# A change to a kernel

A Trainium2 kernel in raw Bass. Each change is traced through the code before it is run; then its result is given, and at the end why.

## The inputs

From the reference program:

~~~python
D_MODEL = 1024
BATCH = 1
SEQ = 256
DEPTH = 2
N_META = 16
GRID_W = 64
GLA_HEADS = 4
GLA_DK = 64
GLA_DV = 128
GLA_KEY = GLA_HEADS * GLA_DK
GLA_VAL = GLA_HEADS * GLA_DV
GLA_RANK = 16
GLA_TAU = 16.0
CHUNK = 64
ATT_HEADS = 8
ATT_KV_HEADS = 2
HEAD_DIM = 64
ATT_Q = ATT_HEADS * HEAD_DIM
ATT_KV = ATT_KV_HEADS * HEAD_DIM
Q_BLOCK = 128
ROPE_THETA = 10000.0
D_FF = 2816
EPS = 1e-6
IN_SIZES = (GLA_KEY, GLA_KEY, GLA_VAL, GLA_VAL, GLA_RANK, GLA_RANK,
            ATT_Q, ATT_KV, ATT_KV, D_MODEL, D_MODEL)
D_IN = sum(IN_SIZES)
SPLIT_POINTS = tuple(int(s) for s in np.cumsum(IN_SIZES)[:-1])
POOL_WINDOWS = (2, 4, 8, 16)
N_POOL_GROUPS = len(POOL_WINDOWS)
POOL_GROUP_DIM = D_MODEL // 8
POOL_DIM = N_POOL_GROUPS * POOL_GROUP_DIM
N_HEADS = D_MODEL // 128
QK_NOPE = 64
QK_ROPE = 32
V_DIM = 64
Q_LORA = 384
KV_LORA = 256
ATTN_DIM = N_HEADS * V_DIM
D_FF_2 = 4 * D_MODEL
N_MOD = 6
IN_SPLITS = (POOL_DIM, Q_LORA, KV_LORA, QK_ROPE, D_MODEL, D_MODEL)
def setup_inputs(seed=0):
    out = dict(first_inputs(seed))
    for name, value in second_inputs(seed + 1).items():
        if name != "x":
            out[name + "_2"] = value
    return out
def setup_inputs(seed=0):
    import zlib
    import numpy as np
    out = dict(_drawn_inputs(seed))
    spreads = {}
    factors = {'gla_b2': 3.128,
     'gla_gn': 6.023,
     'q_norm': 8.0,
     'k_norm': 8.0,
     'b_merge': 8.0,
     'final_norm': 2.754,
     'ln1_g_2': 8.0,
     'ln2_g_2': 4.576,
     'b_ada_2': 2.669,
     'q_norm_g_2': 8.0,
     'kv_norm_g_2': 8.0,
     'pool_scale_2': 8.0,
     'final_g_2': 2.82}
    for name, (base, spread) in spreads.items():
        noise = np.random.default_rng([zlib.crc32(name.encode()), seed]).standard_normal(out[name].shape)
        drawn = base * np.exp(spread * noise) if base else spread * noise
        out[name] = __import__('jax').numpy.asarray(drawn.astype(out[name].dtype))
    for name, factor in factors.items():
        out[name] = (out[name] * factor).astype(out[name].dtype)
    return out
~~~

## The kernel

This version passes the check below. Parts that the changes do not touch are left out, as marked.

~~~python
from contextlib import ExitStack
import numpy as np
import concourse.bass as bass
from concourse import mybir
F32 = mybir.dt.float32
F32R = mybir.dt.float32r
I32 = mybir.dt.int32
ACT = mybir.ActivationFunctionType
ALU = mybir.AluOpType
AX = mybir.AxisListType.X
P = 128
L = 2
D = 1024
KD = D // P
# ... lines 15 to 18 left out
FF = 2816
FG = FF // 256
# ... lines 21 to 23 left out
CHUNKS = [(0, 0, META)] + [(1 + i // 2, 64 * (i % 2), CHUNK) for i in range(4)]
CHUNK_COL = [0, 16, 80, 144, 208]
# ... lines 26 to 28 left out
MH, NOPE, ROPE, VD = 8, 64, 32, 64
QK = NOPE + ROPE
QL, KVL = 384, 256
# ... lines 32 to 50 left out
C_ID, C_ONE, C_INV, C_EPS = 0, 128, 256, 257
# ... lines 52 to 59 left out
C_MASK = C_R32 + 32
C_CNT = C_MASK + 384
C_ALL = C_CNT + 64
V_GAIN, V_BM, V_GN, V_QN, V_KN, V1_ALL = 0, 24, 40, 44, 45, 46
V_LN1, V_LN2, V_QG, V_KVG, V_PS, V2_ALL = 0, 8, 16, 19, 21, 25
G_FN, G_FG, G_C, G_ALL = 0, 8, 16, 24
class Event:
    def __init__(self, line, value):
        self.line, self.value = line, value
class Counts:
    def __init__(self, nc, ctx):
        self.nc = nc
        self.engine = {"pe": nc.tensor, "act": nc.scalar, "dve": nc.vector, "pool": nc.gpsimd, "sp": nc.sync}
# ... lines 73 to 80 stand in the diff
        self.seen = {}
        self.loop = None
        self.made = []
    def done(self, line, ins, by=1):
        ins.then_inc(self.sem[line], by)
        self.count[line] += by
        e = Event(line, self.count[line])
        self.made.append(e)
        return e
    def need(self, engine, *events):
        want = {}
        for e in events:
            if e is None:
                continue
            if isinstance(e, (list, tuple)):
                for x in e:
                    if x is not None:
                        want[x.line] = max(want.get(x.line, 0), x.value)
            else:
                want[e.line] = max(want.get(e.line, 0), e.value)
        for line, value in want.items():
            if self.seen.get((engine, line), 0) >= value:
                continue
# ... lines 104 to 111 stand in the diff
        body(0)
        mid = dict(self.count)
# ... lines 114 to 122 left out
        for e in self.made:
            e.value += (n - 3) * stride[e.line]
        for k in self.count:
            self.count[k] += (n - 3) * stride[k]
        body(n - 1)
# ... lines 128 to 135 stand in the diff
    with ExitStack() as ctx:
        place = [nc.sbuf_base, nc.sbuf_top]
        def sb(name, shape, dt=F32):
            at = (place[0] + 63) // 64 * 64
            place[0] = at + 4 * int(np.prod(shape[1:]))
            assert place[0] <= place[1], (name, place)
            return nc.alloc_sbuf_tensor_at(name, shape, dt, offset=at)
        ct = Counts(nc, ctx)
        done, need = ct.done, ct.need
        pe, act, dve, pool, sp = nc.tensor, nc.scalar, nc.vector, nc.gpsimd, nc.sync
        bank = [ctx.enter_context(nc.psum_tensor(f"bank{i}", [P, 512], F32)) for i in range(8)]
        bank_free = [None] * 8
        x = sb("x", [P, KD, T])
        xn_hi = sb("xn_hi", [P, KD, T], F32R)
        xn_lo = sb("xn_lo", [P, KD, T], F32R)
# ... lines 151 to 159 left out
        cst = sb("cst", [P, C_ALL])
# ... lines 161 to 163 left out
        ident = cst[:, C_ID:C_ID + P]
        ones = cst[:, C_ONE:C_ONE + P]
        eps = cst[:, C_EPS:C_EPS + 1]
        def A(ins):
            return done("act", ins)
        def V(ins):
            return done("dve", ins)
        def M(ins):
            return done("pe", ins)
        def G(ins):
            return done("pool", ins)
        def evacuated(b, *events):
            bank_free[b] = list(events)
        class Stream:
            landed = [None, None]
            split_of = [None] * 4
            unit_free = [None] * 4
            raw_users = [[], []]
        S = Stream()
# ... lines 183 to 187 left out
        def split(pair, u):
            if pair is None or pair.width[u] == 0:
                return
            slot, w = u // 2, pair.width[u]
            at = pair.width[2 * slot] if u % 2 else 0
            src = raw[slot][:, at:at + w]
            need("act", S.landed[slot], S.unit_free[u])
            a = A(act.activation(w_hi[u][:, 0:w], src, ACT.Copy))
            need("dve", S.landed[slot], S.unit_free[u], a)
            v = V(dve.tensor_tensor(w_lo[u][:, 0:w], src, w_hi[u][:, 0:w].bitcast(F32), ALU.subtract))
            S.split_of[u] = [a, v]
            S.raw_users[slot] += [v]
        class Pair:
            def __init__(self, src, width, work, post, lead=None):
                self.src, self.width, self.work, self.post, self.lead = src, width, work, post, lead
        def load_pair(pair):
            for slot in (0, 1):
                if pair.src[slot] is not None:
# ... lines 206 to 224 stand in the diff
                elif cur.work[u] is not None and not (lead and u == cur.lead[0] + 1):
# ... lines 226 to 238 stand in the diff
            return pe.matmul(o, wl, xh, start=False, stop=last)
# ... lines 240 to 247 left out
        def load_log_table():
            act.add_instruction(mybir.InstLoadActFuncSet(name=nc.get_next_instruction_name(), act_func_set_id=LN_EXP_SET))
# ... lines 250 to 253 left out
        full_free = [[], []]
# ... lines 255 to 312 left out
        def split_rows(hi, lo, src, *waits):
            need("act", *waits)
            a = A(act.activation(hi, src, ACT.Copy))
            need("dve", a, *waits)
            v = V(dve.tensor_tensor(lo, src, hi.bitcast(F32), ALU.subtract))
            return [a, v]
        def feature_tile(b, rows, n, k_tiles, xh, xl, ready, col=0, step=P, off=0, ps_rows=None):
# ... lines 320 to 328 left out
        def side_by_side(u0, n, xh, xl, ready):
            def work():
                need("pe", S.split_of[u0], S.split_of[u0 + 1], bank_free[0], bank_free[1])
                for k in range(KD):
                    need("pe", ready[k])
                    for b in range(2):
                        s = slice(k * P, (k + 1) * P)
                        m = product(bank[b][:, 0:n], w_hi[u0 + b][:, s], w_lo[u0 + b][:, s], xh[:, k, 0:n], xl[:, k, 0:n],
                                    k == 0, k == KD - 1)
                        if k == KD - 1:
                            S.unit_free[u0 + b] = M(m)
            return u0, work
# ... lines 341 to 359 left out
        N = SEQ
# ... lines 361 to 364 left out
        place[0] = place[1] - 16 * N - 64
        angle = sb("angle", [96, N])
        turns = sb("turns", [96, N])
        rest = sb("rest", [96, N])
        posi = sb("posi", [96, N], I32)
        place[0] = block_start
# ... lines 371 to 399 left out
        ahead = first_pair(0)
# ... lines 401 to 411 left out
        split(ahead, 0)
        split(ahead, 1)
        need("act", angles)
# ... lines 415 to 420 stand in the diff
            att = [sb(f"att{i}", [P, T]) for i in range(4)]
            msk = sb("msk", [P, 2, T], I32)
            shared_start = place[0]
            h_hi = sb("h_hi", [P, KF, T], F32R)
# ... lines 425 to 430 stand in the diff
            vtok = sb("vtok", [P, 3, 512])
# ... lines 432 to 445 left out
            reused = place[0]
# ... lines 447 to 449 left out
            end_la = place[0]
# ... lines 451 to 457 stand in the diff
            w2c = sb("w2c", [33, 512])
            lrT = sb("lrT", [33, T])
            place[0] = reused
# ... lines 461 to 466 left out
            e_rest = done("vec", sp.dma_start(msk[:, :, :], masks.rearrange("p (d t) -> p d t", d=2)), 16)
            need("pool", e_rest)
            def layer1(l):
                fresh_layer()
                small = done("vec", act.dma_start(v1[:, :], vec1[l]), 16)
# ... lines 472 to 479 stand in the diff
                    o = acc[:, bass.ds(j * 512, 512)]
                    need("dve", ada["landed"])
                    for i in range(4):
                        w, c = ada_raw[:, i * 512:(i + 1) * 512], c_act[:, 4 * f + i:4 * f + i + 1]
                        if i == 0:
                            v = V(dve.tensor_scalar(o, w, c, None, ALU.mult))
                        else:
                            v = V(dve.scalar_tensor_tensor(out=o, in0=w, scalar=c, in1=o, op0=ALU.mult, op1=ALU.add))
                        need("dve", v)
                    ada["used"] = v
# ... lines 490 to 494 left out
                def gate_up(f, i):
# ... lines 496 to 498 left out
                    def gated(j):
                        def post(m):
# ... lines 501 to 503 left out
                            need("dve", m, g, full_free[j])
                            v = V(dve.tensor_tensor(full[:, j, :], gate[:, j, :], bank[2 + j][:, 0:T], ALU.mult))
                            gate_free[j] = v
# ... lines 507 to 520 stand in the diff
                HK = KF // 2
                def down(f, g):
                    o = W1_FFN[f] + FG * 2 * GU_W
                    src = [w1_src(o, DN_W, 2 * DN_W, g), w1_src(o + DN_W, DN_W, 2 * DN_W, g)]
                    def part(half, j):
# ... lines 526 to 537 left out
                    def add(j):
                        def post(m):
                            xk = x[:, bass.ds(2 * g + j, 1), :]
                            need("dve", m)
                            v = V(dve.scalar_tensor_tensor(out=xk, in0=bank[4 + j][:, 0:T].rearrange("p (a t) -> p a t", a=1),
                                                           scalar=0.5, in1=xk, op0=ALU.mult, op1=ALU.add))
                            evacuated(4 + j, v)
                            add_squares(xk.rearrange("p a t -> p (a t)"), v, TA)
                        return post
                    return Pair(src, [1408] * 4, [part(0, 0), part(0, 1), part(1, 0), part(1, 1)], [None, None, add(0), add(1)])
# ... lines 548 to 573 stand in the diff
                    return w1_src(W1_MIX + 2048 * c, 2048)
                def copy_to(dst, b, key, scale=1.0, bias=None):
                    def post(m):
                        need("act", m)
                        if bias is None:
                            e = A(act.activation(dst, bank[b][:, 0:T], ACT.Copy, scale=scale))
# ... lines 580 to 586 left out
                def token_tiles(bs, cols, width=P):
                    def work(wh, wl):
                        for t, (c0, n) in enumerate(TILES):
# ... lines 590 to 592 left out
                            for k in range(KD):
                                need("pe", xn_ready[k])
                                s = slice(k * width, (k + 1) * width)
                                cs = slice(c0, c0 + n)
# ... lines 597 to 607 left out
                def vb_out(m):
                    need("act", m)
                    for t, (c0, n) in enumerate(TILES):
                        e = A(act.activation(vb[0:n, t, :], bank[1][0:n, t * P:(t + 1) * P], ACT.Copy))
                    evacuated(1, e)
                    ev["vb"] = e
# ... lines 614 to 622 stand in the diff
                def log_gates():
                    need("pe", ev["lr"], bank_free[4])
                    for k in range(KD):
                        need("pe", xn_ready[k])
                        ks = slice(32 * k, 32 * k + 32)
                        m = product(bank[4][0:32, 0:T], lr_hi[:, ks], lr_lo[:, ks], xn_hi[:, k, :], xn_lo[:, k, :], k == 0, k == KD - 1)
# ... lines 629 to 903 left out
                def merged_a(ms, bs):
                    def post(m):
                        for mt, b in zip(ms, bs):
                            need("dve", m, ev["sig", 0])
                            v = V(dve.tensor_tensor(gates[:, mt, :], gates[:, mt, :], bank[b][:, 0:T], ALU.mult))
                            evacuated(b, v)
                            ev["ya", mt] = v
                    return post
                def merged_b(ms, bs):
                    def post(m):
                        for mt, b in zip(ms, bs):
                            need("dve", m, ev["ya", mt], ev["sig", 1])
                            v = V(dve.tensor_tensor(gates[:, 8 + mt, :], gates[:, 8 + mt, :], bank[b][:, 0:T], ALU.mult))
                            evacuated(b, v)
                            need("dve", v)
                            v = V(dve.tensor_tensor(gates[:, mt, :], gates[:, mt, :], gates[:, 8 + mt, :], ALU.add))
                            y_ready[mt] = split_rows(y_hi[:, mt, :], y_lo[:, mt, :], gates[:, mt, :], v, xn_free[0])
                    return post
                def mixed_out(mt, b):
                    def post(m):
# ... lines 924 to 928 left out
                def last_gate(m):
                    gate_out(15, 1)(m)
                    xn_free[0] = m
                    gates_sigmoid(0)
                def gates_sigmoid(half):
                    g = gates[:, 8 * half:8 * half + 8, :]
                    need("act", ev["g", 15])
# ... lines 936 to 941 stand in the diff
                                works + [None] * (4 - n), posts + [None] * (4 - n), lead)
                def ytile(b):
                    return feature_tile(b, P, T, KD, y_hi, y_lo, y_ready)
                ab, cd = [0, 1], [2, 3]
                pairs = [
# ... lines 947 to 957 left out
                for i in range(3):
                    pairs.append(pair(10 + 2 * i, [xtile(j % 2) for j in range(4)],
                                      [gate_out(2 + 4 * i + j, j % 2) for j in range(4)]))
                def of_a(bs):
                    return half_tiles(bs, a_hi, a_lo, a_ready)
# ... lines 963 to 969 stand in the diff
                                  [merged_b([4, 5], ab), merged_b([6, 7], cd), mixed_out(0, 0), mixed_out(1, 1)],
                                  side_by_side(2, T, y_hi, y_lo, y_ready)))
                pairs.append(pair(22, [ytile(2), ytile(3), ytile(0), ytile(1)], [mixed_out(2 + j, (2 + j) % 4) for j in range(4)]))
                pairs.append(pair(24, [ytile(2), ytile(3)], [mixed_out(6, 2), mixed_out(7, 3)]))
# ... lines 974 to 976 left out
                def reduce_ada(f):
                    need("pe", ada["used"], bank_free[0])
                    for j in range(48):
                        m = pe.matmul(bank[0][:, j:j + 1], acc[:, j * P:(j + 1) * P], ones[:, 0:1], start=True, stop=True)
                    m = M(m)
                    need("dve", m)
                    mod = mod_all[:, bass.ds(l, 1), :]
# ... lines 984 to 989 stand in the diff
                everything(["act", "dve"])
                sides = [(1, 4, log_gates()), (5, 34, gla()), (8, 38, attention())]
                for i, p in enumerate(pairs):
                    run_pair(p, pairs[i + 1] if i + 1 < len(pairs) else gate_up(1, 0), sides, at=4 * i, lead=p.lead is not None)
                xn_free[0] = S.unit_free[1]
# ... lines 995 to 1006 stand in the diff
        normalise(TB, vg[:, G_FN:G_FN + 8], into=lambda k, v: add_square_on_pe(k, TB, 6, v))
        keep_sumsq(TB, 6)
        place[0] = block_start
# ... lines 1010 to 1015 left out
        place[0] = shared_start
        gates2 = sb("gates2", [P, 16, N])
# ... lines 1018 to 1022 left out
        cq = sb("cq", [P, 3, N])
        ckv = sb("ckv", [P, 2, N])
        cq_hi = sb("cq_hi", [P, 3, N], F32R)
        cq_lo = sb("cq_lo", [P, 3, N], F32R)
        ckv_hi = sb("ckv_hi", [P, 2, N], F32R)
        ckv_lo = sb("ckv_lo", [P, 2, N], F32R)
        k_rot = sb("k_rot", [96, N])
        q_all = sb("q_all", [96, MH, N])
        k_all = sb("k_all", [96, MH, N])
        v_tok = sb("v_tok", [P, 2, 512])
        r_tmp = sb("r_tmp", [96, 2, N])
        scores = sb("scores", [P, 2, 3 * P])
        pt2 = sb("pt2", [P, 2, 3 * P])
        stat2 = sb("stat2", [P, 32])
# ... lines 1037 to 1044 stand in the diff
            small = done("vec", act.dma_start(v2[:, :], vec2[l]), 16)
            def w2_src(off, w, step=0, i=0):
                return weights[:, bass.ds(off + i * step + W2_AT + l * W2_ALL, w)]
            def block_pair(c, works, posts, widths, lead=None):
                n = len(works)
                return Pair([w2_src(M2_OFF[c], M2_WIDTH[c]), w2_src(M2_OFF[c + 1], M2_WIDTH[c + 1]) if widths[2] else None],
                            widths, works + [None] * (4 - n), posts + [None] * (4 - n), lead)
            ev = {}
            cq_ready, ckv_ready, p_ready, pw_ready, a2_ready, y_ready = [None] * 3, [None] * 2, [None] * 4, [None] * 4, [None] * 4, [None] * KD
            def xtile(b, rows=P, ps_rows=None, step=P):
                return feature_tile(b, rows, N, KD, xn_hi, xn_lo, xn_ready, ps_rows=ps_rows, step=step)
            def keep(dst, b, key, rows=slice(0, P), then=None):
                def post(m):
                    need("act", m)
                    ev[key] = A(act.activation(dst, bank[b][rows, 0:N], ACT.Copy))
                    evacuated(b, ev[key])
                    if then is not None:
                        then()
                return post
            def low_rank_norm(src, n_k, width, g0, hi, lo, ready, keys, b=7):
                need("dve", [ev[k] for k in keys], sq_free[1])
                for k in range(n_k):
                    dst = sq2 if k == 0 else gate[:, 0, :]
                    need("dve", gate_free2[0] if k else None)
                    v = V(dve.tensor_tensor(dst[:, 0:N], src[:, k, :], src[:, k, :], ALU.mult))
                    if k:
# ... lines 1071 to 1076 stand in the diff
                r = inverse_root(gate[:, 1, 0:N], bank[b][:, 0:N], 1.0 / width, m, gate_free2[0])
                evacuated(b, r)
# ... lines 1079 to 1085 left out
            def k_rope():
                need("pe", ev["krope"], bank_free[6], bank_free[7])
                pe.matmul(bank[6][RP, 0:N], cst[0:32, C_ID:C_ID + 32], k_rot[0:32, :], start=True, stop=True)
                m = M(pe.matmul(bank[7][RP, 0:N], cst[0:32, C_R32:C_R32 + 32], k_rot[0:32, :], start=True, stop=True))
                need("dve", m, r_free[0])
                v = V(dve.tensor_tensor(r_tmp[RP, 0, :], bank[7][RP, 0:N], sin2[RP, :], ALU.mult))
                evacuated(7, v)
                w = V(dve.tensor_tensor(k_rot[RP, :], bank[6][RP, 0:N], cos2[RP, :], ALU.mult))
                evacuated(6, w)
                need("dve", w)
                v = V(dve.tensor_tensor(k_rot[RP, :], k_rot[RP, :], r_tmp[RP, 0, :], ALU.add))
                r_free[0] = v
                need("act", v)
# ... lines 1099 to 1104 stand in the diff
                    need("pool", ev["pool", g])
                    cur = u_pool[:, g, :]
                    s, i = 1, 0
                    while s < w:
# ... lines 1109 to 1111 left out
                        cur, s, i = dst, 2 * s, 1 - i
# ... lines 1113 to 1133 left out
            def queries_out(h0, bs):
                def post(m):
                    need("act", m)
                    for j in range(4):
                        e = A(act.activation(q_all[:, h0 + j, :], bank[bs[j]][0:QK, 0:N], ACT.Copy))
# ... lines 1139 to 1147 stand in the diff
                    need("dve", m, r_free[0])
                    for i in range(2):
                        v = V(dve.tensor_tensor(r_tmp[RP, i, :], bank[7][RP, i * N:(i + 1) * N], sin2[RP, :], ALU.mult))
                        w = V(dve.tensor_tensor(q_all[RP, h + i, :], q_all[RP, h + i, :], cos2[RP, :], ALU.mult))
                    evacuated(7, v)
# ... lines 1153 to 1159 stand in the diff
                    need("pe", bank_free[b])
                    for k in range(2):
                        need("pe", ckv_ready[k])
                        s = slice((2 * h + k) * 64, (2 * h + k + 1) * 64)
                        m = product(bank[b][0:64, N * (h % 2):N * (h % 2) + N], wh[:, s], wl[:, s], ckv_hi[:, k, :], ckv_lo[:, k, :],
# ... lines 1165 to 1172 left out
            def values(wh, wl):
                for t in range(2):
                    need("pe", bank_free[t])
                    cs = slice(t * P, (t + 1) * P)
# ... lines 1177 to 1182 left out
            def values_out(m):
                need("act", m)
                for t in range(2):
                    e = A(act.activation(v_tok[:, t, :], bank[t][:, :], ACT.Copy))
                    evacuated(t, e)
                ev["v"] = e
# ... lines 1189 to 1236 stand in the diff
                def post(m):
                    need("act", m)
                    ev["pool", g] = A(act.activation(u_pool[:, g, META:T], bank[b][:, 0:N], ACT.Copy))
                    evacuated(b, ev["pool", g])
                return post
# ... lines 1242 to 1256 left out
            def half_tiles(bs, xh, xl, ready):
                def work(wh, wl):
                    for j, b in enumerate(bs):
                        need("pe", bank_free[b])
                        for k in range(4):
                            need("pe", ready[k])
                            s = slice((4 * j + k) * P, (4 * j + k + 1) * P)
                            m = product(bank[b][:, 0:N], wh[:, s], wl[:, s], xh[:, k, :], xl[:, k, :], k == 0, k == 3)
                    return m
                return work
# ... lines 1267 to 1273 stand in the diff
                return post
# ... lines 1275 to 1281 stand in the diff
                        v = V(dve.tensor_tensor(gates2[:, mt, :], gates2[:, mt, :], gates2[:, 8 + mt, :], ALU.add))
                        y_ready[mt] = split_rows(xn_hi[:, mt, TN], xn_lo[:, mt, TN], gates2[:, mt, :], v, xn_free[0])
                return post
            def residual(mt, b, g):
                def post(m):
                    need("dve", m)
                    v = V(dve.scalar_tensor_tensor(out=x[:, mt, TB], in0=bank[b][:, 0:N], scalar=mod[:, g + mt:g + mt + 1],
                                                   in1=x[:, mt, TB], op0=ALU.mult, op1=ALU.add))
# ... lines 1290 to 1299 stand in the diff
                return half_tiles(bs, pw_hi, pw_lo, pw_ready)
            def of_a(bs):
                return half_tiles(bs, a2_hi, a2_lo, a2_ready)
            def ytile(b):
                return feature_tile(b, P, N, KD, xn_hi, xn_lo, y_ready)
# ... lines 1305 to 1315 stand in the diff
                           [1024, 1024, 1152, 1152]),
                block_pair(6, [keys, values, xtile(2), xtile(3)],
                           [keys_out, values_out, gate2_out(0, 2), gate2_out(1, 3)], K4),
            ]
            for i in range(3):
                pairs.append(block_pair(8 + 2 * i, [xtile(j) for j in range(4)], [gate2_out(2 + 4 * i + j, j) for j in range(4)], K4))
# ... lines 1322 to 1332 stand in the diff
                    def post(m):
                        q = j % 2
                        need("dve", m, full_free[q])
                        v = V(dve.tensor_scalar(full[:, q, 0:N], bank[j][:, 0:N], 0.0, None, ALU.max))
                        evacuated(j, v)
                        need("dve", v)
# ... lines 1339 to 1352 stand in the diff
            def ff2(g, half):
                def part(c, j):
                    def work(wh, wl):
                        b = 4 + j
                        if half == 0 and c == 0:
# ... lines 1358 to 1365 left out
                def add(j):
                    def post(m):
# ... lines 1368 to 1383 left out
            need("dve", v, small)
            for i, (g, sc) in enumerate(((V_LN1, 8), (V_LN2, 32))):
                v = V(dve.scalar_tensor_tensor(out=gain[:, i, :], in0=mod[:, sc:sc + 8], scalar=1.0, in1=v2[:, g:g + 8],
# ... lines 1387 to 1401 stand in the diff
            normalise(TB, gain[:, 1, :], mod[:, 24:32])
            clear_sumsq()
            ct.repeat(8, lambda i: run_pair(ff1(i), ff2(0, 0) if isinstance(i, int) and i == 7 else ff1(i + 1),
                                           lead=isinstance(i, int) and i == 0))
            def last_step(g):
                run_pair(ff2(g, 0), ff2(g, 1))
                last = isinstance(g, int) and g == 3
                if last:
                    load_log_table()
# ... lines 1411 to 1417 stand in the diff
        normalise(TB, vg[:, G_FG:G_FG + 8], into=lambda k, v: (
            need("sp", v), sp.dma_start(out[:, k, :], x[:, k, TB]).then_inc(ct.out_sem, 16)))
        sp.wait_ge(ct.out_sem, 16 * KD)
# ... lines 1421 to 1473 left out
    which = (d // 32) * 16 + d % 16
# ... lines 1475 to 1554 left out
~~~

## The check

Each version is built for the chip and then run in the instruction-level simulator with its race detector on. The run must end, and the outputs must be finite and agree with the reference within bounds. A version can fail by a data race, a semaphore race, a deadlock, NaN or inf, wrong values, a read of memory that it has not written, or a refusal by the build. The simulator fills memory that was never written with NaN and refuses most reads of bytes that still belong to an earlier tile.

## Change 1, to the kernel above

~~~diff
--- before.py
+++ after.py
@@ -73,8 +73,6 @@
         lines = ["pe", "act", "dve", "pool", "rawA", "rawB", "small", "vec", "ada"]
         self.sem = {n: ctx.enter_context(nc.semaphore(f"{n}_done")) for n in lines}
         self.out_sem = ctx.enter_context(nc.semaphore("out_done"))
-        self.layer = 0
-        self.kept = {}
         self.reset()
     def reset(self):
         self.count = {n: 0 for n in self.sem}
@@ -104,8 +102,6 @@
             self.seen[engine, line] = value
             if self.loop and value > self.loop["base"][line]:
                 value = value + self.loop["reg"] * self.loop["stride"][line]
-            if line in self.kept:
-                value = value + self.layer * self.kept[line]
             self.engine[engine].wait_ge(self.sem[line], value)
     def repeat(self, n, body):
         base = dict(self.count)
@@ -128,8 +124,7 @@
     def new_layer(self):
         self.nc.all_engine_barrier()
         for n in self.sem:
-            if n not in self.kept:
-                self.nc.gpsimd.sem_clear(self.sem[n])
+            self.nc.gpsimd.sem_clear(self.sem[n])
         self.nc.all_engine_barrier()
         self.reset()
 def program(nc, x0, weights, w2cat, lr_w, vec1, vec2, vecg, ada_w, b_ada, pos, const, masks, out):
@@ -206,19 +201,18 @@
                     load(slot, pair.src[slot])
         def start(pair):
             load_pair(pair)
-            for u in range(3):
+            for u in range(4):
                 split(pair, u)
         def finish(chains):
             for g in chains:
                 for _ in g:
                     pass
-        def run_pair(cur, nxt, sides=(), at=0, extra=None, lead=False):
-            split(cur, 3)
+        def run_pair(cur, nxt, sides=(), at=0, aside=None, lead=False):
             if nxt is not None:
                 load_pair(nxt)
+            if aside is not None:
+                aside[0]()
             for u in range(4):
-                if u:
-                    split(nxt, u - 1)
                 finish([g for _, end, g in sides if end == at + u])
                 if lead and u == cur.lead[0]:
                     cur.lead[1]()
@@ -226,13 +220,17 @@
                     need("pe", S.split_of[u])
                     w = cur.width[u]
                     S.unit_free[u] = M(cur.work[u](w_hi[u][:, 0:w], w_lo[u][:, 0:w]))
+                rest = None
                 if cur.work[u] is not None and cur.post[u] is not None:
-                    cur.post[u](S.unit_free[u])
-                if extra is not None and u == 2:
-                    extra()
+                    rest = cur.post[u](S.unit_free[u])
                 for begin, _, g in sides:
                     if at + u >= begin:
                         next(g, None)
+                split(nxt, u)
+                if rest is not None:
+                    rest()
+                if aside is not None and u == 3:
+                    aside[1]()
         def product(o, wh, wl, xh, xl, first, last):
             pe.matmul(o, wh, xh, start=first, stop=False)
             pe.matmul(o, wh, xl, start=False, stop=False)
@@ -415,6 +413,7 @@
         A(act.activation(sin2[RP, :], angle[RP, :], ACT.Sin))
         A(act.activation(cos2[RP, :], rest[RP, :], ACT.Sin))
         split(ahead, 2)
+        split(ahead, 3)
         if True:
             v1 = sb("v1", [P, V1_ALL])
             bada = sb("bada", [P, 48])
@@ -425,6 +424,7 @@
             h_lo = sb("h_lo", [P, KF, T], F32R)
             acc = sb("acc", [P, ADA_N])
             ada_raw = sb("ada_raw", [P, 2048])
+            ffn_end = place[0]
             place[0] = shared_start
             qa = sb("qa", [P, 2, T])
             ka = sb("ka", [P, 2, T])
@@ -451,7 +451,7 @@
             place[0] = reused
             a_hi = sb("a_hi", [P, 4, T], F32R)
             a_lo = sb("a_lo", [P, 4, T], F32R)
-            place[0] = reused = max(place[0], end_la)
+            place[0] = reused = max(place[0], end_la, ffn_end)
             lr_raw = sb("lr_raw", [P, 256])
             lr_hi = sb("lr_hi", [P, 256], F32R)
             lr_lo = sb("lr_lo", [P, 256], F32R)
@@ -472,8 +472,8 @@
                 small = done("vec", act.dma_start(bada[:, :], b_ada[l]), 16)
                 ada = {"landed": None, "used": None}
                 def ada_load(f, j):
-                    need("pool", ada["used"])
-                    ada["landed"] = done("ada", pool.dma_start(
+                    need("sp", ada["used"])
+                    ada["landed"] = done("ada", sp.dma_start(
                         ada_raw[:, :], ada_w[l, :, bass.ds((f * 12 + j) * 2048, 2048)] if not isinstance(j, int)
                         else ada_w[l, :, (f * 12 + j) * 2048:(f * 12 + j + 1) * 2048]), 16)
                 def ada_piece(f, j):
@@ -507,14 +507,12 @@
                             evacuated(2 + j, v)
                             hh, hl = h_hi[:, bass.ds(2 * i + j, 1), :], h_lo[:, bass.ds(2 * i + j, 1), :]
                             fj = full[:, j:j + 1, :]
-                            need("act", v)
-                            a = A(act.activation(hh, fj, ACT.Copy))
-                            need("dve", a)
-                            v = V(dve.tensor_tensor(hl, fj, hh.bitcast(F32), ALU.subtract))
-                            full_free[j] = [a, v]
-                            if j == 0:
-                                h_ready[0] = h_ready[1]
-                            h_ready[1] = [a, v]
+                            def rest():
+                                full_free[j] = split_rows(hh, hl, fj, v)
+                                if j == 0:
+                                    h_ready[0] = h_ready[1]
+                                h_ready[1] = full_free[j]
+                            return rest
                         return post
                     return Pair(src, [1024] * 4, work, [None, None, gated(0), gated(1)], side_by_side(0, T, xn_hi, xn_lo, xn_ready))
                 h_ready = [None, None]
@@ -548,26 +546,22 @@
                 def ffn(f, gain, nxt, gain_ready=None):
                     normalise(TA, gain, gain_ready=gain_ready)
                     clear_sumsq()
-                    ada_load(f, 0)
                     def step(i):
                         last = isinstance(i, int) and i == FG - 1
-                        def extra():
-                            ada_piece(f, i)
-                            ada_load(f, i + 1)
-                        run_pair(gate_up(f, i), down(f, 0) if last else gate_up(f, i + 1), extra=extra,
+                        run_pair(gate_up(f, i), down(f, 0) if last else gate_up(f, i + 1),
+                                 aside=(lambda: ada_load(f, i), lambda: ada_piece(f, i)),
                                  lead=isinstance(i, int) and i == 0)
                     ct.repeat(FG, step)
                     xn_free[0] = S.unit_free[3]
                     def dstep(g):
                         last = isinstance(g, int) and g == 3
                         if last:
+                            ada_piece(f, FG)
                             if f == 0:
                                 split_low_rank()
                             load_log_table()
                         run_pair(down(f, g), nxt if last else down(f, g + 1))
-                    ada_piece(f, 11)
-                    if f == 0:
-                        load_low_rank()
+                    ada_load(f, FG)
                     ct.repeat(4, dstep)
                 a_ready, b_ready, y_ready = [None] * 4, [None] * 4, [None] * KD
                 def mix_src(c):
@@ -614,9 +608,8 @@
                 def gate_out(j, b):
                     return copy_to(gates[:, j, :], b, ("g", j), bias=v1[:, V_BM + j:V_BM + j + 1])
                 def load_low_rank():
-                    need("act", ada["used"])
-                    done("vec", act.dma_start(lr_raw[:, :], lr_w[l]), 16)
-                    ev["lr_landed"] = done("vec", act.dma_start(w2c[:, :], w2cat[l]), 16)
+                    done("small", act.dma_start(lr_raw[:, :], lr_w[l]), 16)
+                    ev["lr_landed"] = done("small", act.dma_start(w2c[:, :], w2cat[l]), 16)
                 def split_low_rank():
                     ev["lr"] = split_rows(lr_hi[:, :], lr_lo[:, :], lr_raw[:, :], ev["lr_landed"])
                     ev["lr"].append(V(dve.memset(lrT[32:33, :], 1.0)))
@@ -936,6 +929,9 @@
                     ev["sig", half] = A(act.activation(g, g, ACT.Sigmoid))
                     if half:
                         load_log_table()
+                def first_merged(m):
+                    merged_a([0, 1], [0, 1])(m)
+                    gates_sigmoid(1)
                 def pair(c, works, posts, lead=None):
                     n = len(works)
                     return Pair([mix_src(c), mix_src(c + 1) if n == 4 else None], [1024] * n + [0] * (4 - n),
@@ -963,7 +959,7 @@
                 def of_b(bs):
                     return half_tiles(bs, b_hi, b_lo, b_ready)
                 pairs.append(pair(16, [xtile(0), xtile(1), of_a(ab), of_a(cd)],
-                                  [gate_out(14, 0), last_gate, lambda m: (merged_a([0, 1], ab)(m), gates_sigmoid(1)), merged_a([2, 3], cd)]))
+                                  [gate_out(14, 0), last_gate, first_merged, merged_a([2, 3], cd)]))
                 pairs.append(pair(18, [of_a(ab), of_a(cd), of_b(ab), of_b(cd)],
                                   [merged_a([4, 5], ab), merged_a([6, 7], cd), merged_b([0, 1], ab), merged_b([2, 3], cd)]))
                 pairs.append(pair(20, [of_b(ab), of_b(cd), ytile(0), ytile(1)],
@@ -984,6 +980,7 @@
                     v = V(dve.tensor_tensor(mod, bank[0][:, 0:48].rearrange("p (a n) -> p a n", a=1),
                                             bada[:, :].rearrange("p (a n) -> p a n", a=1) if f == 0 else mod, ALU.add))
                     evacuated(0, v)
+                load_low_rank()
                 ffn(0, v1[:, V_GAIN:V_GAIN + 8], pairs[0], small)
                 normalise(TA, v1[:, V_GAIN + 8:V_GAIN + 16], meanwhile=lambda: reduce_ada(0))
                 clear_sumsq()
@@ -995,12 +992,9 @@
                 everything(["act", "dve", "pool"])
                 ffn(1, v1[:, V_GAIN + 16:V_GAIN + 24], first_pair((l + 1) * W1_ALL))
                 reduce_ada(1)
-            ct.kept = {"ada": 16 * 24}
             ct.new_layer()
             with nc.Fori(0, L) as l:
-                ct.layer = l
                 layer1(l)
-                assert ct.count["ada"] == ct.kept["ada"]
                 ct.new_layer()
         TN = slice(0, N)
         fresh_layer()
@@ -1037,8 +1031,6 @@
         a2_hi = sb("a2_hi", [P, 4, N], F32R)
         a2_lo = sb("a2_lo", [P, 4, N], F32R)
         pw_hi, pw_lo = p_hi, p_lo
-        ct.kept = {}
-        ct.sem.pop("ada")
         ct.new_layer()
         def layer2(l):
             fresh_layer()
@@ -1071,6 +1063,7 @@
                         need("dve", v)
                         v = V(dve.tensor_tensor(sq2[:, 0:N], sq2[:, 0:N], gate[:, 0, 0:N], ALU.add))
                         need("dve", v)
+                yield
                 need("pe", v, bank_free[b])
                 m = M(pe.matmul(bank[b][:, 0:N], ones, sq2[:, 0:N], start=True, stop=True))
                 sq_free[1] = m
@@ -1099,6 +1092,7 @@
                 for h in range(MH):
                     e = A(act.activation(k_all[RP, h, :], k_rot[RP, :], ACT.Copy))
                 ev["kr"] = e
+                yield
             r_free = [None]
             def pooling():
                 for g, w in enumerate(POOL_W):
@@ -1139,9 +1133,9 @@
                         evacuated(bs[j], e)
                     ev["q", h0] = e
                 return post
-            def q_rope(h0):
-                for j in range(0, 4, 2):
-                    h = h0 + j
+            def q_rope():
+                for h in range(0, MH, 2):
+                    h0 = h - h % 4
                     need("pe", ev["q", h0], bank_free[7])
                     m = M(pe.matmul(bank[7][RP, 0:2 * N], cst[RP, C_R32:C_R32 + 32],
                                     q_all[RP, h:h + 2, :].rearrange("p h n -> p (h n)"), start=True, stop=True))
@@ -1153,7 +1147,8 @@
                     need("dve", w)
                     v = V(dve.tensor_tensor(q_all[RP, h:h + 2, :], q_all[RP, h:h + 2, :], r_tmp[RP, :, :], ALU.add))
                     r_free[0] = v
-                ev["qr", h0] = v
+                    ev["qr", h0] = v
+                    yield
             def keys(wh, wl):
                 for h in range(MH):
                     b = h // 2
@@ -1189,48 +1184,59 @@
             def attention2():
                 scale = QK ** -0.5
                 p_free, t_free = [None, None], [None, None]
-                for h in range(MH):
-                    j = h % 2
-                    bS, bT, bO = 4 + j, 6, 7
+                bT, bO = 6, 7
+                halves = (slice(0, P), slice(P, 3 * P))
+                def softmax2(h):
+                    j, bS = h % 2, 4 + h % 2
                     need("pe", ev["kr"], ev["k"], ev["qr", 4 * (h // 4)], bank_free[bS])
                     pe.matmul(bank[bS][:, 0:P], q_all[:, h, 0:P], k_all[:, h, 0:P], start=True, stop=True)
                     m = M(pe.matmul(bank[bS][:, P:3 * P], q_all[:, h, P:2 * P], k_all[:, h, :], start=True, stop=True))
-                    yield
                     need("dve", m, p_free[j])
                     c = 8 * (h % 4)
-                    for t, cs in enumerate((slice(0, P), slice(P, 3 * P))):
-                        v = V(dve.tensor_tensor(scores[:, j, cs], bank[bS][:, cs], cst[:, C_MASK + cs.start:C_MASK + cs.stop], ALU.add))
-                        need("dve", v)
+                    v = V(dve.tensor_tensor(scores[:, j, :], bank[bS][:, 0:3 * P], cst[:, C_MASK:C_MASK + 3 * P], ALU.add))
+                    evacuated(bS, v)
+                    need("dve", v)
+                    for t, cs in enumerate(halves):
                         v = V(dve.reduce_max(stat2[:, c + t:c + t + 1], scores[:, j, cs], AX))
-                    evacuated(bS, v)
                     need("dve", v)
                     v = V(dve.tensor_scalar(stat2[:, c + 2:c + 4], stat2[:, c:c + 2], -scale, None, ALU.mult))
                     need("act", v)
-                    for t, cs in enumerate((slice(0, P), slice(P, 3 * P))):
+                    for t, cs in enumerate(halves):
                         a = A(act.activation(scores[:, j, cs], scores[:, j, cs], ACT.Exp, bias=stat2[:, c + 2 + t:c + 3 + t],
                                              scale=scale, accum_out=stat2[:, c + 4 + t:c + 5 + t]))
                     need("dve", a)
                     v = V(dve.reciprocal(stat2[:, c + 6:c + 8], stat2[:, c + 4:c + 6]))
                     need("dve", v)
-                    for t, cs in enumerate((slice(0, P), slice(P, 3 * P))):
+                    for t, cs in enumerate(halves):
                         v = V(dve.tensor_scalar(scores[:, j, cs], scores[:, j, cs], stat2[:, c + 6 + t:c + 7 + t], None, ALU.mult))
+                    return v
+                soft = None
+                for h in range(MH + 1):
+                    if h > 0:
+                        j = (h - 1) % 2
+                        need("pe", soft, bank_free[bT])
+                        for t in range(3):
+                            m = pe.transpose(bank[bT][:, t * P:(t + 1) * P], scores[:, j, t * P:(t + 1) * P], ident)
+                        m = M(m)
+                        p_free[j] = m
+                        need("act", m, t_free[j])
+                        a = A(act.activation(pt2[:, j, :], bank[bT][:, 0:3 * P], ACT.Copy))
+                        evacuated(bT, a)
+                    if h < MH:
+                        soft = softmax2(h)
                     yield
-                    need("pe", v, bank_free[bT])
-                    for t in range(3):
-                        m = pe.transpose(bank[bT][:, t * P:(t + 1) * P], scores[:, j, t * P:(t + 1) * P], ident)
-                    m = M(m)
-                    p_free[j] = m
-                    need("act", m, t_free[j])
-                    a = A(act.activation(pt2[:, j, :], bank[bT][:, 0:3 * P], ACT.Copy))
-                    evacuated(bT, a)
-                    need("pe", a, ev["v"], bank_free[bO] if j == 0 else None)
-                    o = bank[bO][64 * j:64 * j + 64, :]
-                    pe.matmul(o[:, 0:N], v_tok[:, 0, 64 * h:64 * h + 64], pt2[:, j, 0:2 * P], start=True, stop=False)
-                    m = M(pe.matmul(o[:, P:N], v_tok[:, 1, 64 * h:64 * h + 64], pt2[:, j, 2 * P:3 * P], start=False, stop=True))
-                    t_free[j] = m
-                    if j:
-                        a2_ready[h // 2] = split_rows(a2_hi[:, h // 2, :], a2_lo[:, h // 2, :], bank[bO][:, 0:N], m)
-                        evacuated(bO, *a2_ready[h // 2])
+                    if h > 0:
+                        g = h - 1
+                        need("pe", a, ev["v"], bank_free[bO] if j == 0 else None)
+                        o = bank[bO][64 * j:64 * j + 64, :]
+                        pe.matmul(o[:, 0:N], v_tok[:, 0, 64 * g:64 * g + 64], pt2[:, j, 0:2 * P], start=True, stop=False)
+                        m = M(pe.matmul(o[:, P:N], v_tok[:, 1, 64 * g:64 * g + 64], pt2[:, j, 2 * P:3 * P], start=False, stop=True))
+                        t_free[j] = m
+                        if j:
+                            a2_ready[g // 2] = split_rows(a2_hi[:, g // 2, :], a2_lo[:, g // 2, :], bank[bO][:, 0:N], m)
+                            evacuated(bO, *a2_ready[g // 2])
+                    if h < MH:
+                        yield
             def gate2_out(j, b, then=None):
                 return keep(gates2[:, j, :], b, ("g", j), then=then)
             def pool_out(g, b):
@@ -1267,7 +1273,7 @@
             def merged_a(ms, bs):
                 def post(m):
                     for mt, b in zip(ms, bs):
-                        need("dve", m, ev["sig"])
+                        need("dve", m, ev["sig", 0])
                         v = V(dve.tensor_tensor(gates2[:, mt, :], gates2[:, mt, :], bank[b][:, 0:N], ALU.mult))
                         evacuated(b, v)
                         ev["ya", mt] = v
@@ -1275,7 +1281,7 @@
             def merged_b(ms, bs):
                 def post(m):
                     for mt, b in zip(ms, bs):
-                        need("dve", m, ev["ya", mt])
+                        need("dve", m, ev["ya", mt], ev["sig", 1])
                         v = V(dve.tensor_tensor(gates2[:, 8 + mt, :], gates2[:, 8 + mt, :], bank[b][:, 0:N], ALU.mult))
                         evacuated(b, v)
                         need("dve", v)
@@ -1290,10 +1296,18 @@
                     evacuated(b, v)
                     add_squares(x[:, mt, TB], v, TB)
                 return post
+            def gates_sigmoid(half):
+                g = gates2[:, 8 * half:8 * half + 8, :]
+                need("act", ev["g", 15])
+                ev["sig", half] = A(act.activation(g, g, ACT.Sigmoid))
+                if half:
+                    load_log_table()
             def gates_done():
                 xn_free[0] = S.unit_free[1]
-                need("act", ev["g", 15])
-                ev["sig"] = A(act.activation(gates2[:, :, :], gates2[:, :, :], ACT.Sigmoid))
+                gates_sigmoid(0)
+            def first_merged(m):
+                merged_a([0, 1], [0, 1])(m)
+                gates_sigmoid(1)
             ab, cd = [0, 1], [2, 3]
             K4 = [1024] * 4
             def of_p(bs):
@@ -1305,11 +1319,11 @@
             pairs = [
                 block_pair(0, [xtile(j) for j in range(4)],
                            [keep(cq[:, 0, :], 0, "cq0"), keep(cq[:, 1, :], 1, "cq1"),
-                            keep(cq[:, 2, :], 2, "cq2", then=lambda: low_rank_norm(cq, 3, QL, V_QG, cq_hi, cq_lo, cq_ready, ["cq0", "cq1", "cq2"])),
+                            keep(cq[:, 2, :], 2, "cq2"),
                             keep(ckv[:, 0, :], 3, "kv0")], K4, side_by_side(0, N, xn_hi, xn_lo, xn_ready)),
                 block_pair(2, [xtile(0), xtile(1, 32, step=32), xtile(2), xtile(3)],
-                           [keep(ckv[:, 1, :], 0, "kv1", then=lambda: low_rank_norm(ckv, 2, KVL, V_KVG, ckv_hi, ckv_lo, ckv_ready, ["kv0", "kv1"])),
-                            keep(k_rot[0:32, :], 1, "krope", rows=slice(0, 32), then=k_rope),
+                           [keep(ckv[:, 1, :], 0, "kv1"),
+                            keep(k_rot[0:32, :], 1, "krope", rows=slice(0, 32)),
                             pool_out(0, 2), pool_out(1, 3)], [1024, 256, 1024, 1024]),
                 block_pair(4, [xtile(0), xtile(1), queries(0, [2, 3, 4, 5]), queries(4, [0, 1, 2, 3])],
                            [pool_out(2, 0), pool_out(3, 1), queries_out(0, [2, 3, 4, 5]), queries_out(4, [0, 1, 2, 3])],
@@ -1322,11 +1336,13 @@
             pairs.append(block_pair(14, [xtile(0), xtile(1), pool_project],
                                     [gate2_out(14, 0), gate2_out(15, 1, then=gates_done), pool_projected], [1024, 1024, 512, 0]))
             pairs.append(block_pair(16, [of_p(ab), of_p(cd), of_a(ab), of_a(cd)],
-                                    [merged_a([0, 1], ab), merged_a([2, 3], cd), merged_b([0, 1], ab), merged_b([2, 3], cd)], K4))
+                                    [first_merged, merged_a([2, 3], cd),
+                                     merged_b([0, 1], ab), merged_b([2, 3], cd)], K4))
             pairs.append(block_pair(18, [of_p(ab), of_p(cd), of_a(ab), of_a(cd)],
                                     [merged_a([4, 5], ab), merged_a([6, 7], cd), merged_b([4, 5], ab), merged_b([6, 7], cd)], K4))
             for i in range(2):
-                pairs.append(block_pair(20 + 2 * i, [ytile(j) for j in range(4)], [residual(4 * i + j, j, 16) for j in range(4)], K4))
+                pairs.append(block_pair(20 + 2 * i, [ytile(j) for j in range(4)], [residual(4 * i + j, j, 16) for j in range(4)], K4,
+                                        side_by_side(0, N, xn_hi, xn_lo, y_ready) if i == 0 else None))
             f_ready = [None, None]
             def ff1(i):
                 def squared(j):
@@ -1339,14 +1355,12 @@
                         v = V(dve.tensor_tensor(full[:, q, 0:N], full[:, q, 0:N], full[:, q, 0:N], ALU.mult))
                         hh, hl = f_hi[:, bass.ds(4 * i + j, 1), :], f_lo[:, bass.ds(4 * i + j, 1), :]
                         fj = full[:, q:q + 1, 0:N]
-                        need("act", v)
-                        a = A(act.activation(hh, fj, ACT.Copy))
-                        need("dve", a)
-                        v = V(dve.tensor_tensor(hl, fj, hh.bitcast(F32), ALU.subtract))
-                        full_free[q] = [a, v]
-                        if j == 0:
-                            f_ready[0] = f_ready[1]
-                        f_ready[1] = [a, v]
+                        def rest():
+                            full_free[q] = split_rows(hh, hl, fj, v)
+                            if j == 0:
+                                f_ready[0] = f_ready[1]
+                            f_ready[1] = full_free[q]
+                        return rest
                     return post
                 return Pair([w2_src(W2_FF1, 2048, 4096, i), w2_src(W2_FF1 + 2048, 2048, 4096, i)], K4,
                             [xtile(j) for j in range(4)], [squared(j) for j in range(4)], side_by_side(0, N, xn_hi, xn_lo, xn_ready))
@@ -1387,15 +1401,15 @@
                                                op0=ALU.add, op1=ALU.mult))
             normalise(TB, gain[:, 0, :], mod[:, 0:8], gain_ready=[v, small])
             clear_sumsq()
-            sides = [(16, 32, attention2())]
+            sides = [(2, 10, low_rank_norm(cq, 3, QL, V_QG, cq_hi, cq_lo, cq_ready, ["cq0", "cq1", "cq2"])),
+                     (4, 12, low_rank_norm(ckv, 2, KVL, V_KVG, ckv_hi, ckv_lo, ckv_ready, ["kv0", "kv1"])),
+                     (6, 8, k_rope()), (11, 15, q_rope()), (15, 34, attention2())]
             for i, p in enumerate(pairs):
                 if i == 3:
-                    q_rope(0)
-                    q_rope(4)
                     pooling()
                 if i == 7:
                     pooled_split()
-                run_pair(p, pairs[i + 1] if i + 1 < len(pairs) else ff1(0), sides, at=4 * i, lead=i == 0)
+                run_pair(p, pairs[i + 1] if i + 1 < len(pairs) else ff1(0), sides, at=4 * i, lead=p.lead is not None)
             xn_free[0] = S.unit_free[3]
             for e in ("act", "dve"):
                 need(e, *[Event(line, ct.count[line]) for line in ("pe", "act", "dve", "pool")])
@@ -1411,7 +1425,6 @@
                 run_pair(ff2(g, 1), first_pair(W2_AT + (l + 1) * W2_ALL) if last else ff2(g + 1, 0))
             ct.repeat(4, last_step)
         with nc.Fori(0, L) as l2:
-            ct.layer = l2
             layer2(l2)
             ct.new_layer()
         fresh_layer()
~~~

### Trace

1. Hunks in order.
- `Counts`: `layer` and `kept` go, so semaphore `ada` is cleared by every `new_layer`.
- `start`, `run_pair`: unit 3 is split ahead; `split(nxt, u)` follows unit u; posts may return `rest`; `extra` becomes `aside`.
- Setup: `split(ahead, 3)` is added.
- Layout: `ffn_end` raises the address of `lr_raw` and its followers.
- `ada_load` moves from the `pool` queue to `sp`.
- `gated`: the split moves into `rest`.
- `ffn`: load i and piece i share a step; piece 11 moves into the last down step.
- `load_low_rank`: no wait, semaphore `small`, called at layer start.
- Layer 1: `first_merged` replaces a lambda.
- Layer 2: `low_rank_norm`, `k_rope` and `q_rope` become generators (banks 6, 7); `attention2` is pipelined (banks 4 to 7); the sigmoid is halved; pair 20 gets a lead; `squared` uses `rest`; `sides` has new ranges.

2. `ada` counting. Per f, steps 0 to 10 issue loads 0 to 10, and `ada_load(f, FG)` issues load 11, columns up to (12f+12)·2048. `acc` ends at 11·512+512 = 6144 = 48·128. That is 12 loads of 16 per f and 384 per layer. Each load waits for `ada["used"]`, whose `dve` instructions came after `need("dve", ada["landed"])`, so one load is in flight at a time. The last is awaited by `ada_piece(f, FG)` at g = 3, before the barrier in `new_layer`. No increment is left for the clear to meet.

3. `repeat`. Trip 0 has no `ada["used"]` for f = 0, but it still gives one +16, as a middle trip does. In the loop the event from trip 0 exceeds `base`, so the wait gains `reg * stride`. Trip 10 is traced with a Python integer, and piece 11 runs with `g == 3` as an integer. `lead` gives two `M` events for units 0 and 1, as the separate path does, so strides stay equal.

4. `run_pair`. Is `raw` overwritten before unit 3 of `cur` is split? That split was emitted at the end of the previous `run_pair`, or by `start` or `split(ahead, 3)`, and joins `S.raw_users`. `load_pair(nxt)` comes later; the waits inside `load` are in lines left out. `split(nxt, u)` waits for `S.unit_free[u]`, just set by unit u, or by the lead for u0 and u0+1. The lead needs `S.split_of[u0 + 1]`, already made. Every wait points backwards, so there is no cycle.

5. `rest`. Would a post that returns something else be called? The one printed tuple lambda is now `first_merged`, which returns None; printed posts such as `queries_out` and `add` return None too. In `gated` and `squared` the closure sees that call's own `v`. `split_rows` makes `act` wait for `v`, and `dve` for `a` and `v`, as the removed lines did. `full_free` and `h_ready` are set before the next unit's post.

6. Low-rank load. The removed wait on `ada["used"]` protected bytes shared with `ada_raw`. Now `reused = max(place[0], end_la, ffn_end)`, so `lr_raw`, `lr_hi`, `lr_lo` and `w2c` lie above `ada_raw`. Buffers laid over them after the second `place[0] = reused` were used in the previous layer, and a barrier separates that. Two loads on `small` total 32, and `split_low_rank` waits for the second event on `act` and `dve`. PE's use of `w2c` follows through `ev["lr"]`.

7. Space. `h_hi` and `h_lo` take 47872 B, `acc` 24576 and `ada_raw` 8192, so `ffn_end` is 80640 B above `shared_start`. The start address and several tiles are left out, so the total cannot be formed.

8. `ada_load(1, 0)` on `sp`. `ada_raw` shares bytes with the mixing buffers, and `everything(["act", "dve", "pool"])` does not name `sp`. Is the write ordered after mixing? `ada["used"]` predates mixing and gives nothing. In `run_pair`, however, `load_pair(nxt)` precedes `aside[0]()`. For step 0 of f = 1 it reloads `raw`, whose users are the splits of `gate_up(1, 0)`, made during pair 24. The unit-1 split on `act` waits for `unit_free[1]`, the last mixing unit on PE, and its `dve` half follows `mixed_out(7, 3)`. VectorE and ScalarE are strict FIFO per the Trainium skill's PSUM page, and these events are completion increments. So a `raw` wait on `sp` would carry the order. Which queue issues `raw` loads is left out, so this rests on that line.

9. Low-rank norm generators. The `cq` norm begins at slot 2, after the post for `cq2`: squares at 2, bank 7 at 3. The `ckv` norm begins at slot 4, after `kv1`, and waits for `sq_free[1]` before rewriting `sq2`. `k_rope` starts at 6; `krope` landed at 5. `queries` at slot 10 follows end 10, and `keys` at 12 follows end 12. Bank 7 is taken through `bank_free[7]` each time.

10. `q_rope`. Its trips run at 11, 12, 13, 14. `ev["q", 0]` is made at 10, and `ev["q", 4]` in the post at 11, before sides run. `finish` at 15 precedes attention. `ev["qr", 0]` ends as the event of h = 2, which covers h = 0 as well.

11. Attention. `ev["k"]` is made at 12 and `ev["v"]` at 13. Slot 15 does `softmax2(0)`; slot 17 transposes head 0 and does head 1; slot 18 does `pt2` times `v_tok` for head 0. `softmax2(7)` falls at 29, the last transpose at 31, the last product at 32. `finish` at 34 precedes `of_a`, which reads `a2_hi`. `scores[:, j, :]` is rewritten after `p_free[j]`, and `pt2` after `t_free[j]`. Bank 6 is guarded by `bank_free[bT]`; bank 7 is taken at j = 0 and freed at j = 1. The joined mask add covers columns 0 to 383, all written by the two score matmuls.

12. Gates. Half 0 is ready at slot 29, and `merged_a` waits for `ev["sig", 0]`. Half 1 is made at 32, and `merged_b`, first at 34, waits for `ev["sig", 1]`. An `Exp` follows `Sigmoid` at 29; the ScalarE page of the Trainium skill says the back end puts a table load before every activation that needs one.

13. Pair 20's lead uses units 0 and 1, banks 0 and 1, and `y_ready`, which is full after pair 18. `ytile` takes the same weight slices.

14. Weighing. No printed line yields a certain failure. The riskiest access is the `sp` write of `ada_raw` after mixing, closed by `load_pair(nxt)` ahead of `aside[0]()` if `raw` loads are issued on `sp`; next is the unsummed space. The forecast is a pass.

Verdict before the run: it passes the check (chance of passing: 72 in 100).

### Result

The version passed the check.

## Why change 1 passed

A near version failed with a semaphore race:

~~~text
SemaphoreRace: Activation (I-288) waits for semaphore $107 vec_done >= 32, which can be met by Activation (I-263) (incremented it to 16), Activation (I-268) (incremented it to 32) and also by Activation (I-273) (incremented it to 48), Activation (I-278) (incremented it to 64): on hardware the wait may pass after either.
~~~

From that version to this one:

~~~diff
--- before.py
+++ after.py
@@ -609,6 +609,6 @@
                     return copy_to(gates[:, j, :], b, ("g", j), bias=v1[:, V_BM + j:V_BM + j + 1])
                 def load_low_rank():
-                    done("vec", act.dma_start(lr_raw[:, :], lr_w[l]), 16)
-                    ev["lr_landed"] = done("vec", act.dma_start(w2c[:, :], w2cat[l]), 16)
+                    done("small", act.dma_start(lr_raw[:, :], lr_w[l]), 16)
+                    ev["lr_landed"] = done("small", act.dma_start(w2c[:, :], w2cat[l]), 16)
                 def split_low_rank():
                     ev["lr"] = split_rows(lr_hi[:, :], lr_lo[:, :], lr_raw[:, :], ev["lr_landed"])
~~~

The place where this version could most easily have broken is `load_low_rank`. It lost `need("act", ada["used"])` and now runs at the start of the layer, right after the DMAs into `v1` and `bada`, which both count on `vec`.

With `vec` kept, four DMAs of 16 are in flight on one semaphore. The near version's message shows it: a wait for `vec_done >= 32` can be met by I-263 and I-268, and also by I-273 and I-278. The first two are likely the `v1` and `bada` loads, whose event `small` is the wait of 32; the last two are likely `lr_raw` and `w2c`. Nothing orders the later pair after that wait or after the first pair's increments, so 32 may arrive while `bada` or `v1` has not fully landed.

The line that keeps it right is `ev["lr_landed"] = done("small", ...)` with its neighbour: the two low-rank loads count on `small`, so `vec` gets only 32 before that wait. `split_low_rank` waits for the second event, which is the full 32 on `small`. The rule comes from the message, and the DMA page of the Trainium skill agrees: two DMAs in flight that share one semaphore can fill each other's count.

The trace in hindsight. The forecast was right, but no step tested the point that the near version shows. Step 6 gives "Two loads on `small` total 32", which is true, and treats the overlap of bytes and the waits of the loads' readers; it never asks why the line changed from `vec` to `small`, nor which wait of 32 on `vec` was pending. Step 14 names the `sp` write of `ada_raw` and the space as the riskiest places, not this one.

Step 5 is inexact on one point: the removed lines made `dve` wait for `a` alone, while `split_rows` makes it wait for `v` as well; the added wait is harmless, since `a` already follows `v`.

Step 8 rested on the unseen queue of the `raw` loads, step 7 on unseen tiles, and step 4 on the waits inside `load`. The pass settles for the checker that the `ada_raw` write is ordered and that the layout fits; which line orders that write stays unprinted, and the chip was not run.

To carry over. When a DMA is moved earlier or loses a wait, list every DMA then in flight on its semaphore and every pending wait value: a wait is sound only if no later increment can fill its count.
